# A change to a kernel

A Trainium2 kernel in Tile. Each change is traced through the code before it is run; then its result is given, and at the end why.

## The inputs

From the reference program:

~~~python
D_MODEL = 2048
BATCH = 1
SEQ = 512
DEPTH = 1
POOL_WINDOWS = (2, 4, 8, 16)
N_POOL_GROUPS = len(POOL_WINDOWS)
POOL_GROUP_WIDTH = D_MODEL // 8
POOL_WIDTH = N_POOL_GROUPS * POOL_GROUP_WIDTH
HEAD_DIM = 128
N_HEADS = D_MODEL // (2 * HEAD_DIM)
ATTN_WIDTH = N_HEADS * HEAD_DIM
Q_BLOCK = 128
N_BRANCHES = 2
BRANCH_WIDTH = POOL_WIDTH
IN_WIDTH = POOL_WIDTH + 3 * ATTN_WIDTH + N_HEADS
N_EXPERTS = 16
N_EXPERT_GROUPS = 4
EXPERTS_PER_GROUP = N_EXPERTS // N_EXPERT_GROUPS
TOP_K = 2
D_EXPERT = D_MODEL // 2
DISPATCH_BLOCK = 128
N_MOD = 6
EPS = 1e-6
kernel_name = "hybrid_pool_fox_grouped_moe_adaln"
_drawn_inputs = setup_inputs
def setup_inputs(seed: int = 0) -> dict:
    key = jax.random.key(seed)
    ks = jax.random.split(key, 20)
    nrm = jax.random.normal
    D = D_MODEL
    return {
        "x": nrm(ks[0], (BATCH, SEQ, D), jnp.float32),
        "c": nrm(ks[1], (BATCH, D), jnp.float32),
        "w_ada": nrm(ks[2], (DEPTH, D, N_MOD * D), jnp.float32) * (0.5 * D ** -0.5),
        "b_ada": 0.01 * nrm(ks[3], (DEPTH, N_MOD * D), jnp.float32),
        "norm_mix": 1.0 + 0.1 * nrm(ks[4], (DEPTH, D), jnp.float32),
        "norm_moe": 1.0 + 0.1 * nrm(ks[5], (DEPTH, D), jnp.float32),
        "w_in": nrm(ks[6], (DEPTH, D, IN_WIDTH), jnp.float32) * D ** -0.5,
        "b_forget": 3.0 + 0.5 * nrm(ks[7], (DEPTH, N_HEADS), jnp.float32),
        "w_pool": nrm(ks[8], (DEPTH, N_POOL_GROUPS, POOL_GROUP_WIDTH, POOL_GROUP_WIDTH), jnp.float32) * POOL_GROUP_WIDTH ** -0.5,
        "pool_scale": 1.0 + 0.1 * nrm(ks[9], (DEPTH, POOL_WIDTH), jnp.float32),
        "w_branch": nrm(ks[10], (DEPTH, N_BRANCHES, BRANCH_WIDTH, D), jnp.float32) * BRANCH_WIDTH ** -0.5,
        "w_gate": nrm(ks[11], (DEPTH, D, N_BRANCHES * D), jnp.float32) * D ** -0.5,
        "b_gate": 0.01 * nrm(ks[12], (DEPTH, N_BRANCHES * D), jnp.float32),
        "w_out": nrm(ks[13], (DEPTH, D, D), jnp.float32) * D ** -0.5,
        "w_router": nrm(ks[14], (D, N_EXPERTS), jnp.float32) * D ** -0.5,
        "b_router": 0.01 * nrm(ks[15], (N_EXPERTS,), jnp.float32),
        "w_exp_gate": nrm(ks[16], (DEPTH, N_EXPERTS, D, D_EXPERT), jnp.float32) * D ** -0.5,
        "w_exp_up": nrm(ks[17], (DEPTH, N_EXPERTS, D, D_EXPERT), jnp.float32) * D ** -0.5,
        "w_exp_down": nrm(ks[18], (DEPTH, N_EXPERTS, D_EXPERT, D), jnp.float32) * D_EXPERT ** -0.5,
        "norm_final": 1.0 + 0.1 * nrm(ks[19], (D,), jnp.float32),
    }
def setup_inputs(seed=0):
    import zlib
    import numpy as np
    out = dict(_drawn_inputs(seed))
    spreads = {}
    factors = {'b_ada': 2.71, 'b_gate': 46.703, 'pool_scale': 2.769}
    for name, (base, spread) in spreads.items():
        noise = np.random.default_rng([zlib.crc32(name.encode()), seed]).standard_normal(out[name].shape)
        drawn = base * np.exp(spread * noise) if base else spread * noise
        out[name] = __import__('jax').numpy.asarray(drawn.astype(out[name].dtype))
    for name, factor in factors.items():
        out[name] = (out[name] * factor).astype(out[name].dtype)
    return out
~~~

## The kernel

This version passes the check below. Parts that the changes do not touch are left out, as marked.

~~~python
import math
from contextlib import ExitStack
import concourse.bass as bass
import concourse.tile as tile
from concourse import mybir
from concourse._compat import with_exitstack
from concourse.masks import make_identity
F32 = mybir.dt.float32
F32R = mybir.dt.float32r
BF16 = mybir.dt.bfloat16
I32 = mybir.dt.int32
AF = mybir.ActivationFunctionType
ALU = mybir.AluOpType
AX = mybir.AxisListType
PSUM = bass.MemoryType.PSUM
P = 128
D = 2048
T = 512
NB = T // P
KD = D // P
H = 8
E = 16
FE = 1024
IN_W = 4104
MOD_W = 6 * D
EPS = 1e-6
BIG = 1e30
class Raw:
    def __init__(self, load, users):
        self.load, self.users, self.tile = load, users, None
# ... lines 31 to 37 stand in the diff
    def products():
        while late:
            late.pop(0)()
        it = waiting.pop(0)
        for f in it.before:
            f()
        it.mm()
# ... lines 45 to 64 stand in the diff
                products()
    while waiting:
        products()
    while late:
        late.pop(0)()
class Banks:
    def __init__(self, tiles):
        self.tiles = tiles
    def __getitem__(self, index):
        rows, cols = index
        start = cols.start or 0
        stop = 512 * len(self.tiles) if cols.stop is None else cols.stop
        n = start // 512
        assert start < stop <= 512 * (n + 1)
        return self.tiles[n][rows, start - 512 * n:stop - 512 * n]
@with_exitstack
def trunk_kernel(ctx: ExitStack, tc: tile.TileContext, x, c, w_ada, b_ada, norm_mix, norm_moe, w_in,
                 b_forget, w_pool, pool_scale, w_branch, w_gate, b_gate, w_out, w_router, b_router,
                 w_exp_gate, w_exp_up, w_exp_down, norm_final, out, dbg=None):
    nc = tc.nc
    pe, act, dve, gp, sp = nc.tensor, nc.scalar, nc.vector, nc.gpsimd, nc.sync
    ctx.enter_context(tc.manual_schedule())
    x2d = x.rearrange("b t d -> (b t) d")
    out2d = out.rearrange("b t d -> (b t) d")
    wada = w_ada.rearrange("l k m -> (l k) m")
    win = w_in.rearrange("l k m -> (l k) m")
    wgate = w_gate.rearrange("l k m -> (l k) m")
    wout = w_out.rearrange("l k m -> (l k) m")
    zrows = tc.dram_tile([T, D], F32, name="zrows")
    acc = tc.dram_tile([T, D], F32, name="acc")
    modd = tc.dram_tile([4, KD, P], F32, name="modd")
    glob = ctx.enter_context(tc.tile_pool(name="glob", bufs=1, side="left"))
# ... lines 97 to 105 left out
    cact = glob.tile([P, KD], F32, name="cact")
    aT = glob.tile([P, KD], F32, name="aT")
    aM = glob.tile([P, KD], F32, name="aM")
    rstd = glob.tile([P, NB], F32, name="rstd")
    ssq2 = glob.tile([P, NB * 8], F32, name="ssq2")
    wr = glob.tile([P, KD, E], F32, name="wr")
# ... lines 112 to 118 left out
    brow = glob.tile([P, E], F32, name="brow")
    act.dma_start(brow, bass.AP(tensor=b_router.tensor, offset=b_router.offset, ap=[[0, P], [1, E]]))
# ... lines 121 to 124 left out
    before = glob.tile([P, 16], F32, name="before")
    gp.iota(before, pattern=[[-1, 4], [1, 4]], base=0, channel_multiplier=0, allow_small_or_imprecise_dtypes=True)
    dve.tensor_scalar(before, before, 0.5, None, op0=ALU.is_gt)
# ... lines 128 to 136 left out
    cst = glob.tile([P, E], F32, name="cst")
# ... lines 138 to 142 left out
    hpool = h_stack.enter_context(tc.tile_pool(name="hpool", bufs=1, side="left"))
    hh = hpool.tile([P, KD, T], F32R, name="hh")
    hl = hpool.tile([P, KD, T], F32R, name="hl")
    ring = {}
    def open_ring(name, raws, splits):
        if ring:
            ring.pop("stack").close()
        stack = ctx.enter_context(ExitStack())
        ring["pool"] = stack.enter_context(tc.tile_pool(name=name, bufs=1, side="left", reuse_waits="tile"))
        ring.update(stack=stack, raws=raws, splits=splits)
    open_ring("ringA", 4, 3)
    ps_stack = ctx.enter_context(ExitStack())
    psB = ps_stack.enter_context(tc.tile_pool(name="psB", bufs=1, space=PSUM))
# ... lines 156 to 159 left out
    def raw_tile():
        return ring["pool"].tile([P, 2048], F32, name="raw", tag="raw", bufs=ring["raws"])
    def split_tiles(raw, n):
        hi = ring["pool"].tile([P, 1024], F32R, name="whi", tag="whi", bufs=ring["splits"])
        lo = ring["pool"].tile([P, 1024], F32R, name="wlo", tag="wlo", bufs=ring["splits"])
# ... lines 165 to 172 left out
    apool = a_stack.enter_context(tc.tile_pool(name="apool", bufs=1, side="right"))
# ... lines 174 to 187 left out
    xt = [apool.tile([P, D], F32, name=f"xt{b}") for b in range(NB)]
    xnT = apool.tile([P, KD, T], F32, name="xnT")
    sq = apool.tile([P, 1024], F32, name="sq")
    ssq = apool.tile([P, 2 * NB], F32, name="ssq")
    def newton_rstd(r, s, tmp):
        dve.tensor_scalar(s, s, 1.0 / D, EPS, op0=ALU.mult, op1=ALU.add)
# ... lines 194 to 207 left out
    for b in range(NB):
        for hf in range(2):
            xh = xt[b][:, hf * 1024:(hf + 1) * 1024]
            dve.tensor_scalar(xh, xh, rstd[:, b:b + 1], None, op0=ALU.mult)
            pt = pair((2 * b + hf) % 3)
            for k in range(8):
                pe.transpose(pt[:, k * P:(k + 1) * P], xh[:, k * P:(k + 1) * P], ident)
# ... lines 215 to 221 left out
    def ada_a_item(g, q):
        def load():
            r = raw_tile()
            rv = r.rearrange("p (k s c) -> p k s c", k=4, s=2)
            for s in range(2):
                sp.dma_start(rv[:, :, s, :],
                             wada[q * 512:(q + 1) * 512, s * D + g * GW:s * D + (g + 1) * GW].rearrange(
                                 "(k p) c -> p k c", p=P))
            return r
        raw = Raw(load, 1)
        def split():
            r = raw.tile.rearrange("p (k m) -> p k m", k=4)
            if q == 0:
                adacc[g] = apool.tile([P, 512], F32, name="adacc", tag="adacc", bufs=2)
# ... lines 236 to 249 left out
    def ada_a_fin1(g):
        def split():
# ... lines 252 to 254 left out
            a = adacc.pop(g)
            k0 = 2 * g
            for s in range(2):
                for kk in range(2):
                    i = 2 * s + kk
                    cols = slice(s * GW + kk * P, s * GW + (kk + 1) * P)
                    for k in range(KP, KD):
# ... lines 262 to 269 left out
            for k in (k0, k0 + 1):
                h32[k] = apool.tile([P, T], F32, name="h32", tag="h32", bufs=2)
# ... lines 272 to 277 left out
    def ada_a_fin2(g):
        def split():
            for k in (2 * g, 2 * g + 1):
                dve.tensor_tensor(hl[:, k, :], h32.pop(k), hh[:, k, :].bitcast(F32), ALU.subtract)
        return Item(None, split, None)
    FIRST = [(0, 0), (1, 0), (0, 1), (1, 1), (0, 2), (1, 2), (0, 3)]
    def win_a_items(g):
        def load():
            r = raw_tile()
            rows = win[g * 256:(g + 1) * 256, :].rearrange("(k p) c -> p k c", p=P)
            r2 = r.rearrange("p (k c) -> p k c", k=2)
            sp.dma_start(r2[:, :, 0:512], rows[:, :, 1024:1536])
            sp.dma_start(r2[:, :, 512:896], rows[:, :, 2048:2432])
            return r
        raw = Raw(load, 2)
        def item(kk):
# ... lines 294 to 296 left out
                cell["w"] = split_tiles(raw.tile[:, kk * 1024:(kk + 1) * 1024], 896)
            def mm():
                hi, lo = cell["w"]
                if k == 0:
                    st["accp"] = [pair(0), pair(1), pair(2)] + st["accp"]
                for i, (isk, h) in enumerate(FIRST):
                    o = st["accp"][i // 2][:, (i % 2) * 512:(i % 2) * 512 + 512]
                    w0 = isk * 512 + h * P
                    mm3(o, hi[:, w0:w0 + P], lo[:, w0:w0 + P], hh[:, k, :], hl[:, k, :], k == 0,
                        k == KD - 1)
            return [Item(raw, split), Item(None, mm)]
        return item(0) + item(1)
    wa = {g: win_a_items(g) for g in range(8)}
    a_items = []
    for g in range(7):
        a_items += [ada_a_item(g, 0)]
        if g > 1:
            a_items += [wa[g - 2][0]]
        a_items += [ada_a_item(g, 1)]
        if g > 1:
            a_items += [wa[g - 2][2]]
        if g > 0:
            a_items += [ada_a_fin1(g - 1)]
        if g > 1:
            a_items += [wa[g - 2][1], wa[g - 2][3]]
        a_items += [ada_a_item(g, 2)]
        if g > 0:
            a_items += [ada_a_fin2(g - 1)]
        a_items += [ada_a_item(g, 3)]
# ... lines 326 to 332 stand in the diff
    am_stack = ctx.enter_context(ExitStack())
    ampool = am_stack.enter_context(tc.tile_pool(name="ampool", bufs=1, side="right", reuse_waits="tile"))
    bh = ampool.tile([P, H, T], F32R, name="bh")
    bl = ampool.tile([P, H, T], F32R, name="bl")
    fpool = am_stack.enter_context(tc.tile_pool(name="fpool", bufs=1, side="right", reuse_waits="tile"))
    fa = fpool.tile([P, 8192], F32, name="fa")
    vt = fa[:, 0:4096].rearrange("p (b c) -> p b c", b=NB)
    prob = fa[:, 4096:5376]
    probT = fa[:, 5376:6656]
    lfa, lfb = fa[:, 6656:6688], fa[:, 6688:6720]
    bfrow = fa[:, 6720:6728]
    srow = fa[:, 6728:6744]
    triones = fa[:, 6784:7296]
    merged = fa.rearrange("p (n t) -> p n t", n=KD)
    UP = 16
    UW = T + UP
    fb = fpool.tile([P, 4 * 2 * UW], F32, name="fb")
    uall = fb.rearrange("p (g j t) -> p g j t", g=4, j=2)
    ft_stack = ctx.enter_context(ExitStack())
    ftpool = ft_stack.enter_context(tc.tile_pool(name="ftpool", bufs=1, side="left", reuse_waits="tile"))
    ft2 = ftpool.tile([40, T], F32R, name="ft2")
    nsel = ftpool.tile([40, H, P], F32R, name="nsel")
    cmask = ftpool.tile([P, P], BF16, name="cmask")
    identb = ftpool.tile([P, P], BF16, name="identb")
    gp.memset(triones, 1.0)
    gp.affine_select(triones[:, 0:P], triones[:, 0:P], pattern=[[1, P]], compare_op=ALU.is_ge, fill=0.0,
                     base=0, channel_multiplier=-1)
    gp.memset(cmask, 0.0)
    gp.affine_select(cmask, cmask, pattern=[[-1, P]], compare_op=ALU.is_ge, fill=-BIG, base=0,
# ... lines 362 to 399 left out
    def pair_items(w, col0, mh, ml, post, nk=KD, products=feature_major):
        items, cell = [], {}
        for q in range(nk // 8):
            def load(q=q):
                r = raw_tile()
                sp.dma_start(r.rearrange("p (k c) -> p k c", c=256),
                             w[q * 1024:(q + 1) * 1024, col0:col0 + 256].rearrange("(k p) c -> p k c", p=P))
                return r
            raw = Raw(load, 2)
            for hf in range(2):
                def split(raw=raw, hf=hf, q=q):
                    cell[q, hf] = split_tiles(raw.tile[:, hf * 1024:(hf + 1) * 1024], 1024)
                def mm(hf=hf, q=q):
                    if q == 0 and hf == 0:
                        cell["ps"] = next_pair()
                    hi, lo = cell.pop((q, hf))
                    products(cell["ps"], q * 8 + hf * 4, hi, lo, [0, 256, 512, 768], mh, ml, nk)
                items.append(Item(raw, split, mm))
        items[-1].after.append(lambda: post(cell["ps"]))
        return items
    def v_items():
        items = []
        for cg in range(3):
            cell = {}
            c0 = 3072 + 344 * cg
            for q in range(4):
                def load(q=q, c0=c0):
                    r = raw_tile()
                    sp.dma_start(r[:, 0:4 * 344].rearrange("p (k c) -> p k c", c=344),
                                 win[q * 512:(q + 1) * 512, c0:c0 + 344].rearrange("(k p) c -> p k c", p=P))
                    return r
                raw = Raw(load, 2)
                for hf in range(2):
                    def split(raw=raw, hf=hf, q=q, cell=cell):
                        cell[q, hf] = split_tiles(raw.tile[:, hf * 688:(hf + 1) * 688], 688)
                    def mm(hf=hf, q=q, cell=cell, cg=cg):
                        if q == 0 and hf == 0:
                            cell["ps"] = [next_pair(), next_pair()]
                        hi, lo = cell.pop((q, hf))
                        for b in range(NB):
                            o = cell["ps"][b // 2][:, (b % 2) * 512:(b % 2) * 512 + 344]
                            for kk in range(2):
# ... lines 442 to 446 left out
                                pe.matmul(o, lhsT=sl, rhs=hi[:, ws], start=False, stop=k == KD - 1)
                    items.append(Item(raw, split, mm))
# ... lines 449 to 455 left out
            items[-1].after.append(post)
        return items
# ... lines 458 to 472 left out
    def att_scores(h):
        p2, p3 = pair(2), pair(3)
        at = [p2[:, 896:1024], p3[:, 0:256], p2[:, 512:896], p2[:, 0:512]]
        cell = att[h] = {"p2": p2, "p3": p3}
        q, k = qk_slot(h, 0), qk_slot(h, 1)
        for i in (3, 2, 1, 0):
            n = (i + 1) * P
            pe.matmul(at[i], lhsT=q[:, i * P:(i + 1) * P], rhs=k[:, 0:n], start=True, stop=False)
            pe.matmul(at[i], lhsT=nsel[:, h, :], rhs=ft2[:, 0:n], start=False, stop=False)
            pe.matmul(at[i][:, i * P:n], lhsT=identb, rhs=cmask, start=False, stop=True)
        for i in (3, 2, 1, 0):
# ... lines 484 to 486 left out
            dve.tensor_reduce(nm, at[i], axis=AX.X, op=ALU.max, negate=True)
            act.activation(pr, at[i], AF.Exp, bias=nm, accum_out=sm)
# ... lines 489 to 504 left out
    def att_values(h):
        o = att.pop(h)["p3"][:, 512:1024]
# ... lines 507 to 511 left out
    def put_first(pairs):
        for i, (isk, h) in enumerate(FIRST):
            if i // 2 in pairs:
                put_qk(h, isk, st["accp"][i // 2][:, (i % 2) * 512:(i % 2) * 512 + 512])
    items = v_items()
    items[0].before.append(lambda: put_first((0, 1)))
    items[1].before.append(lambda: put_first((2, 3)))
    items[3].after.append(mixer_consts)
    items[-1].after.append(forget)
    items[-1].after.append(lambda: rot.update(ids=[0, 1], i=0))
    def k3_items():
        out_, cell = [], {}
        def load():
            r = raw_tile()
            sp.dma_start(r.rearrange("p (k c) -> p k c", c=P),
                         win[:, 2048 + 384:2048 + 512].rearrange("(k p) c -> p k c", p=P))
            return r
        raw = Raw(load, 2)
        for hf in range(2):
            def split(hf=hf):
                cell[hf] = split_tiles(raw.tile[:, hf * 1024:(hf + 1) * 1024], 1024)
            def mm(hf=hf):
# ... lines 534 to 536 left out
                for kk in range(8):
                    k = hf * 8 + kk
                    ws = slice(kk * P, (kk + 1) * P)
                    mm3(cell["ps"][:, 0:T], hi[:, ws], lo[:, ws], hh[:, k, :], hl[:, k, :], k == 0, k == KD - 1)
# ... lines 541 to 583 left out
    def pool_items():
        def load():
            r = raw_tile()
            sp.dma_start(r.rearrange("p (q c) -> p q c", c=256),
                         w_pool.rearrange("l g (k p) c -> p (l g k) c", p=P))
            return r
        raw = Raw(load, 4)
# ... lines 591 to 607 left out
    def open_g():
        ft_stack.close()
        gp_["pool"] = g_stack.enter_context(tc.tile_pool(name="gpool", bufs=1, side="left", reuse_waits="tile"))
    def ada_b_items(vi, hf):
        cell, out_ = {}, []
        c0 = vi * D + hf * 1024
        for q in range(8):
            def load(q=q):
                r = raw_tile()
                sp.dma_start(r.rearrange("p (k c) -> p k c", k=2),
                             wada[q * 256:(q + 1) * 256, c0:c0 + 1024].rearrange("(k p) c -> p k c", p=P))
                return r
            raw = Raw(load, 1)
            def split(q=q, raw=raw):
                if q == 0:
                    cell["a"] = gp_["pool"].tile([P, 1024], F32, name="acc", tag="acc", bufs=2)
# ... lines 624 to 642 left out
    def mod_rows():
        ps = bank(6)
        rows = gp_["pool"].tile([P, 1024], F32, name="acc", tag="acc", bufs=2)[0:KD, 0:512]
        for i, v in enumerate((shiftM, gateM, gateA, aM)):
            pe.transpose(ps[0:KD, i * P:(i + 1) * P], v, ident)
        dve.tensor_copy(rows, ps[0:KD, :])
        sp.dma_start(modd.rearrange("s k p -> k s p"), rows.rearrange("k (s p) -> k s p", p=P))
    def branch_items(br, p):
        cell = {}
        def gate_post(ps):
            cell["g"] = g = gp_["pool"].tile([P, 2 * T], F32, name="gS", tag="gS", bufs=2)
            for j in range(2):
                n = br * KD + 2 * p + j
# ... lines 656 to 664 left out
        return (pair_items(wgate, br * D + p * 256, hh, hl, gate_post),
# ... lines 666 to 670 left out
    for br in (1, 0):
        for p in range(8):
            gi, yi = branch_items(br, p)
            if br == 1 and p < 4:
                for it, f in zip(gi + yi, pool_windows(p)):
                    it.after.append(f)
# ... lines 677 to 679 left out
            if br == 0 and p == 7:
                for n in range(KD):
                    it = gi[-1] if n < 5 else yi[0] if n < 10 else yi[1]
                    it.after.append(lambda n=n: split_merged(n))
# ... lines 684 to 690 left out
    items += main
    pool_steps = range(pool_at, pool_at + 7)
    ns = slot = 0
    for i, it in enumerate(gates):
        items.append(it)
        if i in pool_steps:
            continue
        while ns < len(side) and (ns < slot * len(side) / (len(gates) - 15)
                                  or i + 1 in pool_steps and side[ns - 1] is None):
            if side[ns] is not None:
                items.append(side[ns])
# ... lines 702 to 705 left out
    b3, c_ = {}, {}
    lg_pair = {}
    def open_b3():
        am_stack.close()
        g_stack.close()
        b3["pool"] = b3_stack.enter_context(tc.tile_pool(name="b3pool", bufs=1, side="left", reuse_waits="tile"))
        rot.update(ids=[0, 1], i=0)
        lg_pair["t"] = pair(3)
        c_["pool"] = c_stack.enter_context(tc.tile_pool(name="cpool", bufs=1, side="right", reuse_waits="tile"))
        c_["sh"] = c_["pool"].tile([P, D], F32, name="shrow")
        c_["gm"] = c_["pool"].tile([P, D], F32, name="gmrow")
        for i, n in enumerate(("sh", "gm")):
            m = modd[i:i + 1].rearrange("s k p -> s (k p)")
            sp.dma_start(c_[n], m.to_broadcast([P, D]))
    def shift_logits():
        w3 = b3["pool"].tile([P, KD, E], F32, name="wshift")
        dve.tensor_tensor(w3, wr, shiftM[:, :, None].to_broadcast([P, KD, E]), ALU.mult)
        wsum = b3["pool"].tile([P, E], F32, name="wsum")
        dve.tensor_reduce(wsum, w3.rearrange("p k e -> p e k"), axis=AX.X, op=ALU.add)
        b3["wsum"] = wsum
    def shift_sum():
        pe.matmul(lg_pair["t"][:, 0:E], lhsT=ones, rhs=b3["wsum"], start=True, stop=True)
        dve.tensor_copy(cst, lg_pair["t"][:, 0:E])
    def b3_tile(name, n=1024):
        return b3["pool"].tile([P, n], F32, name=name, tag=name, bufs=1)
    def out_items(p):
# ... lines 732 to 757 left out
                for b in range(NB):
                    pe.transpose(ps[:, j * T + b * P:j * T + (b + 1) * P],
                                 cell["z"][:, b * 256 + j * P:b * 256 + (j + 1) * P], ident)
                act.activation(zT[:, j * T:(j + 1) * T], ps.tiles[j], AF.Copy)
            cell["zT"] = zT
        def logits():
            lg = lg_pair["t"][:, 512:512 + NB * E]
            for j in range(2):
                k = 2 * p + j
                for b in range(NB):
                    pe.matmul(lg[:, b * E:(b + 1) * E], lhsT=cell["zT"][:, j * T + b * P:j * T + (b + 1) * P],
                              rhs=wr[:, k, :], start=k == 0 and b == 0, stop=k == KD - 1,
                              skip_group_check=True)
        it = pair_items(wout, p * 256, hh, hl, post, products=token_major)
        return it, x_load, z_turn, logits
    outs = [out_items(p) for p in range(8)]
    b3_items = []
    for p in range(8):
        it = outs[p][0]
        if p == 0:
            gates[-1].after += [open_b3, outs[0][1]]
        else:
            it[1].after.append(outs[p - 1][2])
            it[2].after.append(outs[p - 1][3])
            it[1].after.append(outs[p][1])
        b3_items += it
    b3_items[0].after.append(shift_logits)
    b3_items[2].after.append(shift_sum)
    NCR, LSC, LEAD = 8, 2, 4
# ... lines 787 to 794 stand in the diff
        return [c_tile(f"{n}{e % 2}", [P, KD, P], F32R) for n in ("xh", "xl")]
    def x_rows(n, i):
        return c_tile(f"{n}{i}", [P, KD, P], F32R).rearrange("p k s -> p (k s)").bitcast(F32)
    def g_rows():
        t = c_tile("glr", [P, 2 * FE])
        return t[:, 0:FE], t[:, FE:]
    def g_parts():
        t = c_tile("glp", [P, 2, 8, P], F32R)
        return t[:, 0], t[:, 1]
    def w_parts(i):
        return [c_tile(f"{n}{i}", [P, 2048], F32R) for n in ("chi", "clo")]
    c_["splits"] = 0
    def csplit(raw, pieces=1, eng=dve):
        hi, lo = w_parts(c_["splits"] % (LSC + 1))
        c_["splits"] += 1
        n = 2048 // pieces
        for o in range(0, 2048, n):
            act.activation(hi[:, o:o + n], raw[:, o:o + n], AF.Copy)
            eng.tensor_tensor(lo[:, o:o + n], raw[:, o:o + n], hi[:, o:o + n].bitcast(F32), ALU.subtract)
        return hi, lo
    xs, gs, sets = {}, {}, {}
    def cset(e):
        return Banks([bank(4 * (e % 2) + n) for n in range(4)])
    def rows3(ps, sh, sl, hi, lo, first, last, order=(0, 1, 2, 3)):
        parts = [(sh, hi), (sh, lo), (sl, hi)]
        steps = [(n, i) for n in order for i in range(3)] if last else [(n, i) for i in range(3) for n in order]
        for n, i in steps:
            rows, w = parts[i]
            pe.matmul(ps.tiles[n], lhsT=rows, rhs=w[:, n * 512:(n + 1) * 512], start=first and i == 0,
# ... lines 824 to 831 stand in the diff
        raw = Raw(load, 1)
        def split():
            cell["w"] = csplit(raw.tile, eng=gp if e == 0 and k == 0 else dve)
        def mm():
            if k == 0:
                sets[e] = cset(e)
            xh, xl = xs[e]
            rows3(sets[e], xh[:, k, :], xl[:, k, :], *cell.pop("w"), k == 0, k == KD - 1, (0, 2, 1, 3))
# ... lines 840 to 847 stand in the diff
        def split():
            cell["w"] = csplit(raw.tile, 2 if e == E - 1 and k > 5 else 1)
        def mm():
            if k == 0:
                sets[e] = cset(e)
            gh, gl = gs[e]
            rows3(sets[e], gh[:, k, :], gl[:, k, :], *cell.pop("w"), k == 0, k == 7)
        return Item(raw, split, mm)
    def slot_rows(tensor, e, to):
        gp.indirect_dma_start(out=to, out_offset=None, in_=tensor[:],
                              in_offset=bass.IndirectOffsetOnAxis(ap=r_["dest"][:, e:e + 1], axis=0),
                              bounds_check=T - 1, oob_is_err=False)
    def gather(e):
        g = xs[e] = c_tile("G", [P, D]) if e else xs[0]
        slot_rows(zrows, e, g)
    def prep_rows(e, g, q):
        qs = slice(q * 512, (q + 1) * 512)
        dve.scalar_tensor_tensor(g[:, qs], g[:, qs], r_["tab"][:, e, 0:1], c_["sh"][:, qs], op0=ALU.mult, op1=ALU.add)
    turns = {}
    def prep_turn(e, q):
        if q == 0:
            xh, xl = x_parts(e)
            turns[e] = xs[e], cset(max(e, 1))
            xs[e] = (xh, xl)
        (g, ps), (xh, xl) = turns[e], xs[e]
        qs = slice(q * 512, (q + 1) * 512)
        fh, fl = (t.rearrange("p k s -> p (k s)")[:, qs] for t in (xh, xl))
        for k in range(4 * q, 4 * q + 4):
# ... lines 876 to 878 left out
    def glu(e):
        s1, s2 = g_rows()
# ... lines 881 to 896 left out
    def weigh(e):
        y = c_tile("y", [P, D])
        for q in range(4):
            qs = slice(q * 512, (q + 1) * 512)
            dve.scalar_tensor_tensor(y[:, qs], sets[e].tiles[q], r_["tab"][:, e, 1:2], c_["gm"][:, qs], op0=ALU.mult,
# ... lines 902 to 908 left out
    def norm_load(b):
        fin[b] = t = c_tile("y", [P, D]) if b == 2 else x_rows(*{0: ("xh", 0), 1: ("xl", 0), 3: ("xl", 1)}[b])
        sp.dma_start(t, acc[b * P:(b + 1) * P, :])
    def norm_square(b):
        if b == 0:
            fin["ssq"] = c_tile("ns", [P, 2 * NB])
        for q in range(2):
            act.activation(g_rows()[0], fin[b][:, q * FE:(q + 1) * FE], AF.Square,
                           accum_out=fin["ssq"][:, 2 * b + q:2 * b + q + 1])
        gp.tensor_mul(fin[b], fin[b], c_["nf"])
    def norm_rstd(b0, b1):
        s1, r, t1 = (c_tile(n, [P, b1 - b0], F32, 2) for n in ("n1", "nr", "nt"))
# ... lines 921 to 931 left out
    def gather_last():
        xs["last"] = c_tile("G", [P, D])
        slot_rows(acc, E - 1, xs["last"])
    def finish():
        e, g = E - 1, xs["last"]
        y = x_rows("xh", 1)
        ssq, s1, r1, t1 = (c_tile(n, [P, w]) for n, w in (("es", 4), ("e1", 1), ("er", 1), ("et", 1)))
        for q in range(4):
            qs = slice(q * 512, (q + 1) * 512)
            dve.scalar_tensor_tensor(y[:, qs], sets[e].tiles[q], r_["tab"][:, e, 1:2], c_["gm"][:, qs], op0=ALU.mult,
# ... lines 942 to 944 left out
            if q == 0:
                norm_store(3)
            if q < 2:
                gp.tensor_mul(y[:, qs], y[:, qs], c_["nf"][:, qs])
        dve.tensor_reduce(s1, ssq, axis=AX.X, op=ALU.add)
        newton_rstd(r1, s1, t1)
        act.activation(y[:, 0:FE], y[:, 0:FE], AF.Copy, scale=r1)
        dve.scalar_tensor_tensor(y[:, FE:], y[:, FE:], r1, c_["nf"][:, FE:], op0=ALU.mult, op1=ALU.mult)
        gp.indirect_dma_start(out=out2d, out_offset=bass.IndirectOffsetOnAxis(ap=r_["dest"][:, e:e + 1], axis=0),
                              in_=y, in_offset=None, bounds_check=T - 1, oob_is_err=False)
    r_ = {}
    gu = {e: [gu_item(e, k) for k in range(KD)] for e in range(E)}
    dn = {e: [d_item(e, k) for k in range(8)] for e in range(E)}
    c_items = gu[0][:]
    for e in range(E):
        nxt = gu.get(e + 1, [])
        c_items += nxt[:LEAD] + dn[e] + nxt[LEAD:]
        if nxt:
            gu[e][15].after.append(lambda e=e: glu(e))
            nxt[LEAD - 3].after.append(lambda e=e: glu_turn(e))
        else:
            gu[e][15].now += [lambda e=e: glu(e), lambda e=e: glu_turn(e)]
        if e + 1 < E:
            dn[e][7].after.append(lambda e=e: put_out(e))
    dn[14][7].after.append(gather_last)
    gu[15][9].after += [lambda b=b: norm_load(b) for b in range(3)]
    gu[15][15].after.append(lambda: norm_load(3))
    gu[15][15].after += [lambda: norm_square(0), lambda: norm_square(1), lambda: norm_rstd(0, 2)]
# ... lines 973 to 986 stand in the diff
        return
    b3_stack.close()
    ring.pop("stack").close()
    h_stack.close()
    kept = ctx.enter_context(tc.tile_pool(name="kept", bufs=1, side="left", reuse_waits="tile"))
    c_["left"] = ctx.enter_context(tc.tile_pool(name="cleft", bufs=1, side="left", reuse_waits="tile"))
    rt_stack = ctx.enter_context(ExitStack())
    rt = rt_stack.enter_context(tc.tile_pool(name="rt", bufs=1, side="left", reuse_waits="tile"))
    NBE = NB * E
    def rtile(name, n=NBE, dt=F32, bufs=1):
        return rt.tile([P, n], dt, name=name, tag=name, bufs=bufs)
    def b_e(t):
        return t.rearrange("p (b e) -> p b e", e=E)
    def over(t, n):
        return t[:, :, None].to_broadcast([P, t.shape[1], n])
    v4 = kept.tile([P, NBE * 4], F32, name="v4")
# ... lines 1003 to 1008 stand in the diff
    eid, thr, mb3 = rtile("eid", P), rtile("thr", P), rtile("mb3", NB * NR, BF16)
    gp.memset(mb3, 0.0)
    for j in range(3):
        js = slice(32 * j, 32 * j + 32)
        gp.memset(thr[js], 128.0 * (j + 1))
        gp.iota(eid[js], pattern=[[0, P]], base=0, channel_multiplier=1, allow_small_or_imprecise_dtypes=True)
    s4, rs2, t4 = (glob.tile([P, NB], F32, name=n) for n in ("s4", "rs2", "t4"))
    dve.tensor_reduce(s4, ssq2.rearrange("p (b k) -> p b k", k=8), axis=AX.X, op=ALU.add)
    newton_rstd(rs2, s4, t4)
    lg = rtile("lg")
    dve.tensor_tensor(b_e(lg), b_e(lg_pair["t"][:, 512:512 + NBE]), over(rs2, E), ALU.mult)
    dve.tensor_tensor(b_e(lg), b_e(lg), cst[:, None, :].to_broadcast([P, NB, E]), ALU.add)
    m4 = rtile("m4", NB)
    dve.tensor_reduce(m4, b_e(lg), axis=AX.X, op=ALU.max)
    dve.tensor_tensor(b_e(lg), b_e(lg), over(m4, E), ALU.subtract)
    pr = rtile("pr")
    act.activation(pr, lg, AF.Exp)
    c_items[0].split()
    c_items[0].split = None
    dve.tensor_reduce(t4, b_e(pr), axis=AX.X, op=ALU.add)
    dve.reciprocal(t4, t4)
    dve.tensor_tensor(b_e(pr), b_e(pr), over(t4, E), ALU.mult)
    sel = rtile("sel")
    dve.tensor_tensor(b_e(sel), b_e(pr), brow[:, None, :].to_broadcast([P, NB, E]), ALU.add)
    sg = sel.rearrange("p (g i) -> p g i", i=4)
    ge = rtile("ge", 4 * NBE)
    ge4 = ge.rearrange("p (g j i) -> p g j i", j=4, i=4)
    dve.tensor_tensor(ge4, sg[:, :, :, None].to_broadcast([P, NBE // 4, 4, 4]),
# ... lines 1037 to 1039 left out
    n1, n2, top = rtile("n1"), rtile("n2"), rtile("top")
    dve.tensor_reduce(n1.rearrange("p (g i) -> p g i", i=4), ge4.rearrange("p g j i -> p g i j"), axis=AX.X, op=ALU.add)
    dve.tensor_reduce(n2.rearrange("p (g i) -> p g i", i=4), ge4, axis=AX.X, op=ALU.add)
    dve.tensor_tensor(n1, n1, n2, ALU.subtract)
    tg = top.rearrange("p (g i) -> p g i", i=4)
    dve.tensor_tensor(tg, n1.rearrange("p (g i) -> p g i", i=4), prev[:, None, :].to_broadcast([P, NBE // 4, 4]),
                      ALU.is_lt)
    dve.tensor_mul(sel, sel, top)
    g1, g2 = rtile("g1", 16), rtile("g2", 16)
    dve.tensor_reduce(g1, sg, axis=AX.X, op=ALU.add)
    v3, o3 = (t.rearrange("p (b n) -> p b n", n=4) for t in (g1, g2))
    dve.tensor_reduce(m4, v3, axis=AX.X, op=ALU.max)
    dve.tensor_tensor(o3, v3, over(m4, 4), ALU.is_equal)
    dve.tensor_tensor(o3, o3, prio[:, None, :].to_broadcast([P, NB, 4]), ALU.mult)
    dve.tensor_reduce(m4, o3, axis=AX.X, op=ALU.max)
    dve.tensor_tensor(o3, o3, over(m4, 4), ALU.is_equal)
    mb = kept.tile([P, NBE], BF16, name="mb")
    dve.tensor_tensor(mb.rearrange("p (g i) -> p g i", i=4), tg, over(g2, 4), ALU.mult)
    pp = bank(0)
    pe.matmul(pp[:, 0:NBE], lhsT=striu, rhs=mb, start=True, stop=False, skip_group_check=True)
    for b in range(1, NB):
        pe.matmul(pp[:, b * E:NBE], lhsT=onesb, rhs=mb[:, 0:NBE - b * E], start=False, stop=b == NB - 1,
                  skip_group_check=True)
    dve.tensor_mul(pr, pr, mb)
    dve.tensor_reduce(t4, b_e(pr), axis=AX.X, op=ALU.add)
    dve.reciprocal(t4, t4)
    dve.tensor_tensor(vv[:, :, :, 2], b_e(pr), over(t4, E), ALU.mult)
    dve.tensor_copy(vv[:, :, :, 1], over(rs2, E))
    posm = kept.tile([P, NBE], F32, name="posm")
    dve.scalar_tensor_tensor(posm, pp[:, 0:NBE], 1.0, mb, op0=ALU.add, op1=ALU.mult)
    r_["tab"] = tab = glob.tile([P, E, 2], F32, name="tab")
# ... lines 1071 to 1077 stand in the diff
    def table(e):
        ps, oh = bank(4 * (e % 2) + 1), ohs.pop(e)
        for b in range(NB):
            pe.matmul(ps[:, 0:4], lhsT=oh[:, b, :], rhs=vv[:, b, e, :], start=b == 0, stop=b == NB - 1)
        dve.tensor_scalar(dest[:, e:e + 1], ps[:, 0:1], float(T), None, op0=ALU.add)
        dve.tensor_copy(tab[:, e, :], ps[:, 1:3])
    more, morei = kept.tile([P, 17], F32, name="more"), kept.tile([1, 17], I32, name="morei")
    def overflow_list():
        full, fullb = rtile("full", 1), rtile("fullb", 1, BF16)
        place, oh8 = rtile("place", 1), rtile("oh8", 8)
        dve.tensor_copy(mb3.rearrange("p (b j e) -> p b j e", b=NB, j=3)[:, :, :, 0:E],
                        b_e(mb)[:, :, None, :].to_broadcast([P, NB, 3, E]))
        def filled():
            po = bank(5)
            for b in range(NB):
                pe.matmul(po[0:NR, 0:1], lhsT=mb3[:, b * NR:(b + 1) * NR], rhs=onesb[:, 0:1], start=b == 0,
                          stop=b == NB - 1)
            dve.tensor_tensor(fullb[0:NR], po[0:NR, 0:1], thr[0:NR, 0:1], ALU.is_gt)
            dve.tensor_copy(full[0:NR], fullb[0:NR])
        def placed():
            pq = bank(6)
            pe.matmul(pq[0:NR, 0:1], lhsT=striu[0:NR, 0:NR], rhs=fullb[0:NR], start=True, stop=True)
            dve.scalar_tensor_tensor(place[0:NR], pq[0:NR, 0:1], 1.0, full[0:NR], op0=ALU.add, op1=ALU.mult)
            dve.tensor_scalar(oh8[0:NR], slot1[0:NR, 0:8], place[0:NR], None, op0=ALU.is_equal)
        def listed():
            pl = bank(7)
            pe.matmul(pl[:, 0:8], lhsT=eid[0:NR], rhs=oh8[0:NR], start=True, stop=True)
            pe.matmul(pl[:, 8:16], lhsT=thr[0:NR], rhs=oh8[0:NR], start=True, stop=True)
            pe.matmul(pl[:, 16:17], lhsT=ones[0:NR], rhs=full[0:NR], start=True, stop=True)
# ... lines 1107 to 1109 left out
    def close_routing():
        rt_stack.close()
        last = ctx.enter_context(tc.tile_pool(name="last", bufs=1, side="left", reuse_waits="tile"))
        c_["nf"] = last.tile([P, D], F32, name="nf")
        act.dma_start(c_["nf"], bass.AP(tensor=norm_final.tensor, offset=norm_final.offset, ap=[[0, P], [1, D]]))
    def blocks_past_first():
        n_more = nc.values_load(morei[0:1, 16:17], min_val=0, max_val=7)
        with tc.For_i(0, n_more, 1) as i:
            e = nc.values_load(morei[0:1, bass.ds(i, 1)], min_val=0, max_val=E - 1)
            first = c_tile("first", [P, 1])
            dve.tensor_copy(first, more[:, bass.ds(i + 8, 1)])
            place4, val4 = c_tile("place4", [P, NB]), c_tile("val4", [P, NB, 4])
# ... lines 1122 to 1125 left out
            oh = w_parts(1)[0].bitcast(F32)
            for b in range(NB):
                dve.tensor_scalar(oh[:, b * P:(b + 1) * P], slot1, place4[:, b:b + 1], None, op0=ALU.is_equal)
                pe.matmul(ps[:, 0:4], lhsT=oh[:, b * P:(b + 1) * P], rhs=val4[:, b, :], start=b == 0,
                          stop=b == NB - 1)
            tb, di = c_tile("tb", [P, 4]), c_tile("di", [P, 1], I32)
# ... lines 1132 to 1138 left out
            dve.scalar_tensor_tensor(row, row, tb[:, 1:2], c_["sh"], op0=ALU.mult, op1=ALU.add)
# ... lines 1140 to 1156 left out
            turned(row, D, his, los)
            ps = cset(0)
            for k in range(KD):
                rows, ks = slice(k % 8 * P, k % 8 * P + P), slice(k * P, (k + 1) * P)
                rows3(ps, his[k // 8][:, rows], los[k // 8][:, rows],
                      *weights([(0, wg3[bass.ds(e, 1), ks, :]), (FE, wu3[bass.ds(e, 1), ks, :])]),
                      k == 0, k == KD - 1)
            glr = row[:, 0:FE]
            for q in range(2):
                qs = slice(q * 512, (q + 1) * 512)
                act.activation(glr[:, qs], ps.tiles[q], AF.Silu)
                dve.tensor_mul(glr[:, qs], ps.tiles[2 + q], glr[:, qs])
            turned(glr, FE, his, los)
            ps = cset(0)
            for k in range(8):
                ks = slice(k * P, (k + 1) * P)
                rows3(ps, his[0][:, ks], los[0][:, ks], *weights([(0, wd3[bass.ds(e, 1), ks, :])]), k == 0, k == 7)
            for q in range(4):
                qs = slice(q * 512, (q + 1) * 512)
                dve.scalar_tensor_tensor(row[:, qs], ps.tiles[q], tb[:, 2:3], c_["gm"][:, qs], op0=ALU.mult,
                                         op1=ALU.mult)
            gp.indirect_dma_start(out=acc[:], out_offset=idx, in_=row, in_offset=None, bounds_check=T - 1,
                                  oob_is_err=False, compute_op=ALU.add)
    slot_hits(0)
    table(0)
    gather(0)
    def prep_first():
        for q in range(4):
            prep_rows(0, xs[0], q)
        prep_turn(0, 0)
    for q in range(1, 4):
        gu[0][q].before.append(lambda q=q: prep_turn(0, q))
    c_items.insert(1, Item(None, prep_first))
    for e in range(E - 1):
        (dn[e - 1][4] if e else gu[0][2]).after.append(lambda e=e: slot_hits(e + 1))
        gu[e][LEAD + 1].after.append(lambda e=e: table(e + 1))
        gu[e][LEAD + 1].after.append(lambda e=e: gather(e + 1))
        for q in range(4):
            gu[e][11 + q // 2].after.append(lambda e=e, q=q: prep_rows(e + 1, xs[e + 1], q))
            gu[e][13 + q // 2].after.append(lambda e=e, q=q: prep_turn(e + 1, q))
    gu[0][6].after.append(close_routing)
# ... lines 1198 to 1204 stand in the diff
_OUTS = [((1, T, D), "float32")]
def kernel(**inputs):
    import numpy as _np
    import concourse.bacc as _bacc
    from concourse.bass_utils import run_bass_kernel_spmd as _run
    nc = _bacc.Bacc("TRN2", target_bir_lowering=False, num_devices=1)
    arrays, args = {}, []
    for name in _INS:
        a = _np.ascontiguousarray(inputs[name])
        arrays[f"in_{name}_dram"] = a
        args.append(nc.dram_tensor(f"in_{name}_dram", a.shape, mybir.dt.from_np(a.dtype),
                                   kind="ExternalInput").ap())
    for i, (shape, dtype) in enumerate(_OUTS):
        dt = mybir.dt.from_np(_np.dtype(dtype))
        args.append(nc.dram_tensor(f"out_{i}_dram", shape, dt, kind="ExternalOutput").ap())
    with tile.TileContext(nc) as tc:
        trunk_kernel(tc, *args)
    r = _run(nc, [arrays], core_ids=[0])
    return r.results[0]["out_0_dram"]
~~~

## The check

Each version is built for the chip and then run in the instruction-level simulator with its race detector on. The run must end, and the outputs must be finite and agree with the reference within bounds. A version can fail by a data race, a semaphore race, a deadlock, NaN or inf, wrong values, a read of memory that it has not written, or a refusal by the build. The simulator fills memory that was never written with NaN and refuses most reads of bytes that still belong to an earlier tile. Tile gives a tile its slot at its first write; tiles of one tag take their slots in the order in which the code first writes them, while other ready work may be reordered; a deadlock over slots is found when the kernel is built. The race detector takes semaphore waits and drains, with what follows from them, as order. Queue order serves between TensorE's matmuls and transposes, except in the row-tile case below; on another engine it does not order a compute instruction's write after an earlier compute instruction's read, whatever the distance. It also counts as data races, when nothing orders them, two engines on one PSUM bank and 32-partition quadrant, reads included; two matmuls from different row tiles of one tiling mode into one bank and quadrant; and two Pool instructions in which different Q7 cores both read or both write the same 16 partitions, the cores being counted from each operand's start partition. A wait on an engine's compute instruction covers its earlier compute instructions. Most reads of SBUF or PSUM bytes last written under another tensor's name are refused, padding included.

## Change 1, to the kernel above

~~~diff
--- before.py
+++ after.py
@@ -31,7 +31,31 @@
 class Item:
     def __init__(self, raw=None, split=None, mm=None):
         self.raw, self.split, self.mm, self.before, self.now, self.after = raw, split, mm, [], [], []
-def run_items(items, bufs, split_ahead, held=0):
+class Ring:
+    def __init__(self, size, held=0):
+        self.size, self.held = size, held
+    def take(self, now, n):
+        if self.held >= self.size:
+            return None
+        self.held += 1
+        return True
+    def give(self, tile):
+        self.held -= 1
+class Slots:
+    def __init__(self, own, lent):
+        self.free, self.lent, self.used = list(own), lent, []
+    def take(self, now, n):
+        for tile, spans in self.lent:
+            if not any(u is tile for u in self.used) and any(a <= now and n <= b for a, b in spans):
+                self.used.append(tile)
+                return tile
+        return self.free.pop(0) if self.free else None
+    def give(self, tile):
+        left = [u for u in self.used if u is not tile]
+        if len(left) == len(self.used):
+            self.free.append(tile)
+        self.used = left
+def run_items(items, ring, split_ahead):
     n = len(items)
     nl = 0
     waiting, late = [], []
@@ -45,20 +69,21 @@
         for f in it.now:
             f()
         late.extend(it.after)
-    for it in items:
+    for i, it in enumerate(items):
         while nl < n:
             r = items[nl].raw
             if r is not None and r.tile is None:
-                if held >= bufs:
+                tile = ring.take(i, nl)
+                if tile is None:
                     break
-                r.tile = r.load()
-                held += 1
+                r.tile = r.load() if tile is True else r.load(tile)
             nl += 1
         if it.split:
             it.split()
         if it.raw is not None:
             it.raw.users -= 1
-            held -= it.raw.users == 0
+            if it.raw.users == 0:
+                ring.give(it.raw.tile)
         if it.mm:
             waiting.append(it)
             if len(waiting) > split_ahead:
@@ -326,7 +351,7 @@
     a_items += [wa[5][0], ada_a_item(7, 0), ada_a_fin1(6), wa[5][2], wa[5][1], wa[5][3], ada_a_item(7, 1),
                 ada_a_fin2(6), wa[6][0], wa[6][2], wa[6][1], wa[6][3], ada_a_item(7, 2), wa[7][0], wa[7][2],
                 ada_a_item(7, 3), ada_a_fin1(7), ada_a_fin2(7), wa[7][1], wa[7][3]]
-    run_items(a_items, ring["raws"], ring["splits"] - 1)
+    run_items(a_items, Ring(ring["raws"]), ring["splits"] - 1)
     a_stack.close()
     open_ring("ringB", 3, 2)
     RB, LSB = 3, 1
@@ -787,8 +812,8 @@
     wg3 = w_exp_gate.rearrange("l e k f -> (l e) k f")
     wu3 = w_exp_up.rearrange("l e k f -> (l e) k f")
     wd3 = w_exp_down.rearrange("l e f d -> (l e) f d")
-    def craw_tile():
-        return c_["pool"].tile([P, 2048], F32, name="craw", tag="craw", bufs=NCR)
+    def craw_tile(i):
+        return c_["pool"].tile([P, 2048], F32, name=f"craw{i}")
     def c_tile(name, shape, dt=F32, bufs=1):
         return c_["left"].tile(shape, dt, name=name, tag=name, bufs=bufs)
     def x_parts(e):
@@ -824,8 +849,7 @@
                       stop=last and i == 2)
     def gu_item(e, k):
         cell = {}
-        def load():
-            r = craw_tile()
+        def load(r):
             sp.dma_start(r[:, 0:FE], wg3[e, k * P:(k + 1) * P, :])
             sp.dma_start(r[:, FE:], wu3[e, k * P:(k + 1) * P, :])
             return r
@@ -840,8 +864,7 @@
         return Item(raw, split, mm)
     def d_item(e, k):
         cell = {}
-        def load():
-            r = craw_tile()
+        def load(r):
             sp.dma_start(r, wd3[e, k * P:(k + 1) * P, :])
             return r
         raw = Raw(load, 1)
@@ -973,14 +996,16 @@
     dn[15][1].after += [lambda: norm_square(2), lambda: norm_store(0)]
     dn[15][6].after += [lambda: norm_store(1), lambda: norm_square(3), lambda: norm_rstd(2, 4), lambda: norm_store(2)]
     dn[15][7].after.append(finish)
+    craws = []
     def prefetch(it):
-        it.raw.tile = it.raw.load()
+        craws.append(craw_tile(len(craws)))
+        it.raw.tile = it.raw.load(craws[-1])
     for i in range(NCR):
         b3_items[3 + 3 * i].after.append(lambda i=i: prefetch(c_items[i]))
     sqrt_set = glob.tile([P, 1], F32, name="sqrtset")
     b3_items[-1].before.append(lambda: act.activation(sqrt_set, epst, AF.Sqrt))
     items += b3_items
-    run_items(items, RB, LSB)
+    run_items(items, Ring(RB), LSB)
     outs[7][2]()
     outs[7][3]()
     if dbg == "B3":
@@ -1003,6 +1028,24 @@
     vv = v4.rearrange("p (b e c) -> p b e c", e=E, c=4)
     gp.tensor_copy(vv[:, :, :, 0], over(tokid, E))
     gp.memset(vv[:, :, :, 3], 0.0)
+    at = {id(it): n + (n > 0) for n, it in enumerate(c_items)}
+    def step(e, k):
+        return at[id((gu[e] + dn[e])[k])] if 0 <= e < E else -9 if e < 0 else len(at)
+    GU15, D7 = KD - 1, KD + 7
+    lent = [(x_rows(n, i), [(step(e, GU15) + 4, step(e + 1, 13)) for e in range(i - 2, E - 1, 2)])
+            for i in (1, 0) for n in ("xh", "xl")]
+    lent.append((c_tile("y", [P, D]), [(step(e, D7) + 5, step(e + 1, D7)) for e in range(-1, E - 1)]))
+    lent.append((c_tile("glr", [P, 2 * FE]), [(step(e + 1, 1) + 4, step(e + 1, GU15)) for e in range(-1, E - 1)]))
+    lent[-1][1][0] = (0, step(0, GU15))
+    lent.append((c_tile("glp", [P, 2, 8, P], F32R).rearrange("p o k s -> p (o k s)").bitcast(F32),
+                 [(step(e, D7) + 4, step(e + 2, 1)) for e in range(-1, E - 2)]))
+    slots = Slots([], lent)
+    for n, it in enumerate(c_items):
+        if it.raw.tile is None:
+            t = slots.take(0, n + 1)
+            if t is None:
+                break
+            it.raw.tile = it.raw.load(t)
     xs[0] = c_tile("G", [P, D])
     gp.memset(xs[0], 0.0)
     NR = 96
@@ -1071,7 +1114,7 @@
     r_["dest"] = dest = glob.tile([P, E], I32, name="dest")
     ohs = {}
     def slot_hits(e):
-        oh = rtile("oh", NB * P) if e < 2 else g_rows()[0][:, 0:NB * P]
+        oh = rtile("oh", NB * P) if e < 2 else c_tile("G", [P, D])[:, 0:NB * P]
         ohs[e] = oh = oh.rearrange("p (b s) -> p b s", b=NB)
         dve.tensor_tensor(oh, slot1[:, None, :].to_broadcast([P, NB, P]),
                           b_e(posm)[:, :, e:e + 1].to_broadcast([P, NB, P]), ALU.is_equal)
@@ -1198,7 +1241,7 @@
     for f in overflow_list():
         f()
     blocks_past_first()
-    run_items(c_items, NCR, LSC, NCR)
+    run_items(c_items, slots, LSC)
 _INS = ["x", "c", "w_ada", "b_ada", "norm_mix", "norm_moe", "w_in", "b_forget", "w_pool", "pool_scale",
         "w_branch", "w_gate", "b_gate", "w_out", "w_router", "b_router", "w_exp_gate", "w_exp_up",
         "w_exp_down", "norm_final"]
~~~

### Trace

1. The diff, hunk by hunk.
- `run_items(items, ring, split_ahead)`: the integer count gives way to `Ring` (a counter) or `Slots` (lists `free`, `lent`, `used`). `take` gets the current item and the item being loaded.
- The phase A and phase B calls pass `Ring(ring["raws"])` and `Ring(RB)`.
- `craw_tile(i)`: eight separately named tiles `craw0`..`craw7` instead of tag `craw` with `NCR` slots.
- `gu_item` and `d_item`: `load(r)` receives its tile.
- `prefetch` makes one craw tile per call.
- `lent`: one handle each for tags `xh1`, `xl1`, `xh0`, `xl0`, `y`, `glr`, `glp` in `c_["left"]`, with windows of item indices; up to five further loads before the routing.
- `slot_hits(e)` for e >= 2 moves its one-hot from `glr` to tag `G`.
- The last `run_items` takes `slots`.

2. `Ring`. Old test: `held >= bufs` breaks, else load and add one. `Ring.take` does the same and returns True, so `r.load()` runs. `give` subtracts when users reach 0. Phases A and B keep their load order. Closed by `tile is True`.

3. The craw tiles. `for i in range(NCR)` calls `prefetch(c_items[i])`, giving eight tiles of [128, 2048] F32, 8 KiB per partition each, 64 KiB as before. On `give`, a craw is not in `used`, so `self.free.append(tile)` returns it. Each has its own name, and every later load goes through the same handle, so the write after the last split is an ordinary tracked dependency. No newer tile competes for that slot. Sound.

4. Item indices. `at` uses `n + (n > 0)` because `c_items.insert(1, ...)` comes later. The order is gu0, then gu1[0:4], dn0, gu1[4:], and so on. So gu0[0]=0, gu0[1..15]=2..16, gu1[0..3]=17..20, dn0=21..28, gu1[4..15]=29..40, gu2[0..3]=41..44, dn1=45..52, gu2[4..15]=53..64. The inserted item has `raw` None, so it takes no tile. The indices agree.

5. The early loads. Items with n=0..7 hold craws. n=8 calls `take(0, 9)`: the `xh1` window is (-9+4, step(0,13)) = (-5, 14), taken. Then 10 takes `xl1`; the `xh0` and `xl0` first windows are (-5, -9), empty; 11 takes `y` with (-4, 28); 12 takes `glr` with (0, 16); 13 takes `glp` with (-5, 18); 14 finds nothing and breaks. Every tile is wholly written by its DMAs: two halves of 1024 columns, or all 2048. No unwritten read in these.

6. The `G` one-hot. `slot_hits(2)` hangs on dn0[4] (index 25). The preceding `G` (expert 1) was last read by `prep_turn(1, 3)` after gu0[14] (index 15). `table(2)` reads it after gu1[5], then `gather(2)` makes the next `G` in the same hook list. At the end, `slot_hits(15)` runs after dn13[4] and `gather_last` after dn14[7], later. The view [P, 512] is sliced before the rearrange. Tiles of the tag are used strictly one after another; nothing conflicts.

7. Are the lent handles also used one after another with the tiles of their tags? `c_tile` ends in `c_["left"].tile(shape, dt, name=name, tag=name, bufs=bufs)`: each call makes a new tile object, with one slot per tag. The lent handle is made once, in `lent.append((c_tile("y", [P, D]), ...))`, and `Slots.take` returns that same object in every window. The owner `weigh(e)` makes its own: `y = c_tile("y", [P, D])`.

8. Run `y` by hand. Call the lent object Y0. Its first write is the early load for item 11 (step 5). It is given back at item 11 and may be taken again for an index up to 28. `dn[0][7].after` runs `put_out(0)`, whose printed companion `weigh` makes Y1 and writes it with `dve.scalar_tensor_tensor(y[:, qs], sets[e].tiles[q], ...)`. The line joining `put_out` to `weigh` is left out, but windows opening at `step(e, D7)+5` match it.
Next window: (step(0,23)+5, step(1,23)) = (33, 52). At i=33 the loader is roughly eight to thirteen items ahead, so n is about 41 to 46, at most 52. `take` scans lent tiles before `free`, so Y0 is returned and `sp.dma_start` writes it again, then a split reads it.
So Y0 has accesses before and after Y1, on one slot.

9. Could this be only an overlap of bytes that dependencies order? Tile gives Y1 the slot at Y1's first write, and Y0's slot is released only after all of Y0's accessors. Those include loads for expert 1 and later. These are traced after Y1's first write and also wait for splits, matmuls and other slots behind `weigh(0)`. On the same queue, the later instructions cannot precede it: under `tc.manual_schedule()` VectorE keeps its written order, so the later `csplit` subtractions reading Y0 lie behind the write of Y1 on `dve`. Y1 waits for Y0's release; Y0's last reader waits behind Y1. That is a cycle.

10. Is it confined to `y`? `xh1`: the lent handle is written for item 9; `prep_turn(1, 0)` makes `x_parts(1)` after gu0[13] (index 14) and writes a new `xh1`; the lent handle returns in window (step(1,15)+4, step(2,13)) = (44, 62). Same cycle, met even earlier in the trace, since `prep_turn(1, 0)` precedes `weigh(0)`. `glr` (`g_rows()` in `glu(0)`) follows: its second window is (step(1,1)+4, step(1,15)) = (22, 40). The `xh0` handle is first written in window (20, 38), after `x_parts(0)`, so its first turn is in order; `x_parts(2)` then meets the repeat from the next window on. A middle trip, e=7, only repeats this alternation.

11. Do the windows fail on bytes too? The last `xh0` window ends at gu15[13], yet `norm_load(0)` takes `xh0` after gu15[9]. With s=step(14,15), the window is (s+4, s+22) and `norm_load` comes at s+18. The loader at s+4 is near s+14, and that tile returns near there with the loader past s+22. So actual use probably ends before; this adds nothing certain.

12. Weighing. The phase A and B loops, the craws, the indices and the `G` move hold. The fault is the persistent handles: one tile object per single-slot tag, used again after a newer tile of that tag was written. Under release-after-all-accessors the newer tile never gets its slot, on every schedule, and this should be found at the build. A lesser possibility, were the slot released otherwise, is a refused read through the stale handle. The forecast is a deadlock over slots, first at tag `xh1` or `xl1`.

Verdict before the run: it deadlocks (chance of passing: 14 in 100).

### Result

The version deadlocked.

~~~text
DeadlockException: Deadlock detected!
Tile xh1_9741 (needed by I-9751, InstActivation from kernel.py::900) is waiting for a slot of tag 'xh1' (without tag= or offset=, a tile's tag is its name) of pool 'cleft' (bufs=1); all of that tag's slots are held by xh1_8789.
If the tiles on a line above must be live at the same time, raise bufs= for their tag or give some of them another tag.
  line 1263, in kernel: with tile.TileContext(nc) as tc:
~~~

## Trying a fix

Steps 9 and 10 found it: xh1_8789 is the handle kept in `lent`, and xh1_9741, needed by I-9751, is likely the tile of `x_parts(1)` in `prep_turn(1, 0)`. Each `take` must make a new tile; the last windows must also end before `norm_load`.

~~~diff
--- before.py
+++ after.py
@@ -46,11 +46,11 @@
         self.free, self.lent, self.used = list(own), lent, []
     def take(self, now, n):
-        for tile, spans in self.lent:
-            if not any(u is tile for u in self.used) and any(a <= now and n <= b for a, b in spans):
-                self.used.append(tile)
-                return tile
+        for make, spans in self.lent:
+            if not any(m is make for m, _ in self.used) and any(a <= now and n <= b for a, b in spans):
+                self.used.append((make, make()))
+                return self.used[-1][1]
         return self.free.pop(0) if self.free else None
     def give(self, tile):
-        left = [u for u in self.used if u is not tile]
+        left = [u for u in self.used if u[1] is not tile]
         if len(left) == len(self.used):
             self.free.append(tile)
@@ -1033,10 +1033,13 @@
         return at[id((gu[e] + dn[e])[k])] if 0 <= e < E else -9 if e < 0 else len(at)
     GU15, D7 = KD - 1, KD + 7
-    lent = [(x_rows(n, i), [(step(e, GU15) + 4, step(e + 1, 13)) for e in range(i - 2, E - 1, 2)])
+    lent = [(lambda n=n, i=i: x_rows(n, i),
+             [(step(e, GU15) + 4, min(step(e + 1, 13), step(E - 1, 9))) for e in range(i - 2, E - 1, 2)])
             for i in (1, 0) for n in ("xh", "xl")]
-    lent.append((c_tile("y", [P, D]), [(step(e, D7) + 5, step(e + 1, D7)) for e in range(-1, E - 1)]))
-    lent.append((c_tile("glr", [P, 2 * FE]), [(step(e + 1, 1) + 4, step(e + 1, GU15)) for e in range(-1, E - 1)]))
+    lent.append((lambda: c_tile("y", [P, D]),
+                 [(step(e, D7) + 5, min(step(e + 1, D7), step(E - 1, 9))) for e in range(-1, E - 1)]))
+    lent.append((lambda: c_tile("glr", [P, 2 * FE]),
+                 [(step(e + 1, 1) + 4, step(e + 1, GU15)) for e in range(-1, E - 1)]))
     lent[-1][1][0] = (0, step(0, GU15))
-    lent.append((c_tile("glp", [P, 2, 8, P], F32R).rearrange("p o k s -> p (o k s)").bitcast(F32),
+    lent.append((lambda: c_tile("glp", [P, 2, 8, P], F32R).rearrange("p o k s -> p (o k s)").bitcast(F32),
                  [(step(e, D7) + 4, step(e + 2, 1)) for e in range(-1, E - 2)]))
     slots = Slots([], lent)
~~~

Each loan becomes its own tile, last read by a split inside its window, before the next owner's first write; so one slot per tag suffices and no space is added. Capping at `step(E - 1, 9)` keeps the last loans of `y`, `xh0` and `xl0` clear of `norm_load`. The left-out loop tiles and the `G` one-hot, whose bytes partly gathered tiles inherit, remain the risk; the deadlock came after the loop, which speaks for the early loans. Chance of passing: 77 in 100.

The patched version passed the check.

The run bears out the cause: a new tile per loan cures the deadlock for the check; the patched version was not run on a chip. That the last windows "must also end before `norm_load`" is unproven by this run. They give up some late prefetch: `y`'s last window starts at gu15[8] and now ends at gu15[9]. That I-9751 belongs to `prep_turn(1, 0)` rests on left-out lines.

## Why change 1 failed

A one-slot tag serves tiles one after another: a newer tile gets the slot only when every access to the older tile is done. An access traced after the newer tile's first write still counts. Where that access itself waits behind the write, through its queue or its data, neither can go first. Before the change, loads went to tag `craw`, which shared no slot with these tags, and each `c_tile` call made a new tile.

On a chip. The build stops while the instructions are being ordered, so no program exists and nothing reaches a chip.

The trace in hindsight. Steps 7 to 10 decided it: one object per single-slot tag, reused after a newer tile of that tag. Step 12 forecast `xh1` or `xl1`, and the message bears it out.

Step 11's "s+18" holds: with s = step(14, 15), the four items gu15[0..3], eight of dn14 and gu15[4..9] put gu15[9] at s+18, and s+22 is gu15[13]. Whether a loan would still be live there rests on the step's guess about the loader. The patched version ends the window at s+18, so its run does not settle that. Step 8 rested on left-out lines for `put_out`.

To carry over. When a change keeps a handle to a tile and hands it out again, check whether a newer tile must take the same slot between two of its uses, and whether the later use waits behind that tile's first write. If so, give each loan a new tile, or the handle a slot that the newer tiles do not need.
